# A change to a kernel

A Trainium2 kernel in raw Bass. Each change is traced through the code before it is run; then its result is given, and at the end why.

## The inputs

From the reference program:

~~~python
D_MODEL = 1024
BATCH = 1
SEQ = 128
DEPTH = 2
DEC_BATCH = 1
DEC_SEQ = 256
PAST_LEN = 128
GRID_W = 64
D_A = D_MODEL
CONV_A_WIDTH = 3
D_B = D_MODEL
CONV_B_WIDTH = 31
HEAD_DIM = 64
N_Q_HEADS = D_MODEL // HEAD_DIM
N_KV_HEADS = N_Q_HEADS // 4
KV_GROUP = N_Q_HEADS // N_KV_HEADS
D_Q = N_Q_HEADS * HEAD_DIM
D_KV = N_KV_HEADS * HEAD_DIM
Q_BLOCK = 128
ROPE_THETA = 10000.0
N_EXPERTS = 16
N_GROUPS = 4
EXPERTS_PER_GROUP = N_EXPERTS // N_GROUPS
TOPK_GROUPS = 1
TOP_K = 2
D_EXPERT = D_MODEL // 2
MOE_BLOCK = 128
N_BRANCHES = 3
SECTION_WIDTHS = (D_A, D_A, D_A, D_B, D_B, D_Q, D_KV, D_KV, N_BRANCHES * D_MODEL)
SPLIT_POINTS = tuple(int(s) for s in np.cumsum(SECTION_WIDTHS)[:-1])
IN_COLS = sum(SECTION_WIDTHS)
N_MOD = 6
DEEPNORM_ALPHA = (2 * DEPTH) ** 0.25
DEEPNORM_BETA = (8 * DEPTH) ** -0.25
LN_EPS = 1e-5
RMS_EPS = 1e-6
kernel_name = 'hybrid_diffusion_prefix_trunk_step'
~~~

The reference program's inputs, by name, type and shape:

~~~text
x_prompt: float32 [1, 128, 1024]
x_sample: float32 [1, 256, 1024]
c: float32 [1, 1024]
c_ctx: float32 [1024]
cache_k: float32 [1, 2, 128, 4, 64]
cache_v: float32 [1, 2, 128, 4, 64]
w_in: float32 [2, 1024, 9728]
conv_a_w: float32 [2, 3, 1024]
w_a_out: float32 [2, 1024, 1024]
conv_b_w: float32 [2, 31, 1024]
conv_b_b: float32 [2, 1024]
norm_b_g: float32 [2, 1024]
norm_b_b: float32 [2, 1024]
w_b_out: float32 [2, 1024, 1024]
q_norm_g: float32 [2, 64]
k_norm_g: float32 [2, 64]
w_c_out: float32 [2, 1024, 1024]
w_o: float32 [2, 1024, 1024]
w_ada: float32 [2, 1024, 6144]
b_ada: float32 [2, 6144]
ln_g: float32 [2, 2, 1024]
ln_b: float32 [2, 2, 1024]
w_router: float32 [1024, 16]
router_bias: float32 [16]
w_gate_up: float32 [2, 16, 1024, 1024]
w_down: float32 [2, 16, 512, 1024]
~~~

## The kernel

This version passes the check below. Parts that the changes do not touch are left out, as marked.

~~~python
import math
from contextlib import ExitStack
import numpy as np
import concourse.bass as bass
from concourse import mybir
F32 = mybir.dt.float32
F16 = mybir.dt.float16
I32 = mybir.dt.int32
ALU = mybir.AluOpType
ACT = mybir.ActivationFunctionType
AX = mybir.AxisListType
P = 128
BLK = 96
STAGES, SPLITS = 6, 3
PCOL = 256
WSCALE = 64.0
UNSCALE = 1.0 / WSCALE
HEAD = 64
GRID_W = 64
LN_EPS, RMS_EPS = 1e-5, 1e-6
CONVB, CONVA, CONVBB, NBG, NBB, LNG, LNB, BADA, QG, KG, NPAR = 0, 31, 34, 35, 36, 37, 39, 41, 47, 48, 49
def shape_constants():
    ident = np.eye(P, dtype=np.float32)
    mean_of_model = np.full((P, P), 1.0 / 1024, np.float32)
    head_mean = np.kron(np.eye(2), np.full((HEAD, HEAD), 1.0 / HEAD)).astype(np.float32)
    rot = np.zeros((P, P), np.float32)
    for d in range(P):
        if d % 32 < 16:
            rot[d, d + 16] = -1.0
        else:
            rot[d, d - 16] = 1.0
    half = 16
    freqs = np.power(np.float32(10000.0), -np.arange(half, dtype=np.float32) / np.float32(half)).astype(np.float32)
    token = np.arange(256)
    row, col = (token // GRID_W).astype(np.float32), (token % GRID_W).astype(np.float32)
    ang = np.zeros((P, 256), np.float32)
    for d in range(P):
        pos = row if d % 64 < 32 else col
        ang[d] = pos * freqs[d % 16]
    earlier = np.triu(np.ones((P, P), np.float32), 1) / 1024
    iota16 = np.tile(np.arange(16, dtype=np.float32), (P, 1))
    table = np.concatenate(
        [ident, mean_of_model, head_mean, rot.T, earlier, np.cos(ang), np.sin(ang), iota16], axis=1)
    return np.ascontiguousarray(table, np.float32), np.tile(np.arange(768), (P, 1)).astype(np.float16)
def section_panels():
    order = [("ada", j) for j in range(8)]
    order += [("bg", 0), ("bu", 0), ("bg", 1), ("bu", 1)]
    order += [("q", j) for j in range(4)] + [("k", 0), ("v", 0)]
    order += [("bg", 2), ("bu", 2), ("bg", 3), ("bu", 3)]
    for j in range(4):
        order += [("ac", j), ("ax", j), ("ab", j)]
    for j in range(4):
        order += [("ga", j), ("wa", j)]
    ada = iter(range(8, 24))
    for s in "cb":
        for j in range(4):
            order += [("g" + s, j), ("ada", next(ada)), ("w" + s, j), ("ada", next(ada))]
    order += [("o", j) for j in range(4)]
    return order
MIX = section_panels()
NMIX = len(MIX)
NEXP = 16
SLOT_STEP = 512
EXPERT_FIRST = (("gate", 0), ("up", 0), ("gate", 1), ("up", 1))
EXPERT_LOOP = (("gate", 0), ("down", 0), ("down", 1), ("up", 0), ("gate", 1), ("up", 1))
EXPERT_LAST = (("down", 0), ("down", 1))
EXPERT_PANELS = NEXP * 6
BANK = dict(gate=0, up=4, down=6)
NPANEL = NMIX + EXPERT_PANELS
COLS = dict(ab=0, ac=1024, ax=2048, bu=3072, bg=4096, q=5120, k=6144, v=6400, ga=6656, gb=7680, gc=8704)
TILES_OF = dict(ada=1, v=3)
RMS_AT = {MIX.index(k): range(2 * i, 2 * i + 2)
          for i, k in enumerate([("q", 1), ("q", 2), ("q", 3), ("k", 0), ("v", 0)])}
ROPE_AT = {MIX.index(("bg", 2)): range(0, 4), MIX.index(("bu", 2)): range(4, 5)}
ATT0 = MIX.index(("bg", 3))
NBATCH = 12
TILE0 = []
for _kind, _j in MIX:
    TILE0.append(TILE0[-1] + _n if TILE0 else 0)
    _n = TILES_OF.get(_kind, 2)
NTILE = TILE0[-1] + _n
BY_ACT = {"bg", "q", "k", "v", "ac", "ga", "gb", "gc"}
TILE_KIND = [k for k, _j in MIX for _ in range(TILES_OF.get(k, 2))]
NPROJ = 3
GRPS = ((0, slice(0, 128)), (1, slice(128, 384)))
def tiles_freed(upto, act):
    return sum((k in BY_ACT) == act for k in TILE_KIND[:upto])
def act_count(n, i):
    return tiles_freed(TILE0[n] + i + 1, True)
def dve_count(n, i):
    return tiles_freed(TILE0[n] + i + 1, False)
NT_ACT, NT_DVE = tiles_freed(NTILE, True), tiles_freed(NTILE, False)
NSMALL = 27
DVE_STEPS, ACT_STEPS, POOL_STEPS = 255, 8, 308
G_USERS = [MIX.index((k, j)) for k in ("bu", "wa", "wc", "wb") for j in range(4)]
POOL_CHUNKS = 5
_beside = [(MIX.index(("ac", 1)) + i, 5) for i in range(19)]
_taps = [(ch, t) for ch in range(POOL_CHUNKS, 8) for t in range(31)]
CONV_TAPS = {}
for _n, _k in _beside:
    CONV_TAPS[_n], _taps = _taps[:_k], _taps[_k:]
assert not _taps
SILU_AT = {MIX.index(("wc", 2)) + 1 + i: chs for i, chs in enumerate((range(0, 2), range(2, 6), range(6, 8)))}
LNB_AT = MIX.index(("wc", 1))
def build(nc, x_prompt, x_sample, c, c_ctx, cache_k, cache_v, w_in, conv_a_w, w_a_out, conv_b_w, conv_b_b,
          norm_b_g, norm_b_b, w_b_out, q_norm_g, k_norm_g, w_c_out, w_o, w_ada, b_ada, ln_g, ln_b,
          w_router, router_bias, w_gate_up, w_down, table, iota, y_prompt, y_sample, new_k, new_v):
    DEPTH = w_in.shape[0]
    ALPHA = float((2 * DEPTH) ** 0.25)
    ctx = ExitStack()
    with ctx:
        def sb(name, shape, dt=F32):
            return ctx.enter_context(nc.sbuf_tensor(name, shape, dt))
        def sem(name):
            return ctx.enter_context(nc.semaphore(name))
        stage = sb("stage", [P, STAGES, 2048])
        split = sb("split", [P, SPLITS, 2, 2048], F16)
        arena = sb("arena", [P, 31336])
        tab = sb("tab", [P, 5 * 128 + 512 + 16])
        ident, mean_mat, head_mat, rot_mat, earlier_mat = (tab[:, 128 * i:128 * i + 128] for i in range(5))
        cos_t, sin_t, iota16 = tab[:, 640:896], tab[:, 896:1152], tab[:, 1152:1168]
        params = sb("params", [P, DEPTH, 8 * NPAR])
        cur = sb("cur", [P, 8, NPAR])
        mod = sb("mod", [P, 6, 8, 2])
        cond_split = sb("cond_split", [P, 2, 8, 2], F16)
        wr = sb("wr", [P, 8, 16])
        rbias = sb("rbias", [P, 16])
        qg8 = sb("qg8", [P, 1])
        eps = sb("eps", [P, 3])
        std = sb("std", [P, 400])
        mx = sb("mx", [P, 48])
        rsum = sb("rsum", [P, 2, 48])
        slots_i = sb("slots_i", [1, 16], I32)
        PS = ctx.enter_context(nc.psum_tensor("PS", [P, 8, 512], F32))
        def region(at, *dims, dt=F32):
            n = math.prod(dims)
            words = n if dt == F32 else n // 2
            v = arena[:, at:at + words]
            if dt != F32:
                v = v.bitcast(dt)
            if len(dims) == 2:
                v = v.rearrange("p (a b) -> p a b", a=dims[0])
            if len(dims) == 3:
                v = v.rearrange("p (a b c) -> p a b c", a=dims[0], b=dims[1])
            return v
        X = region(0, 8, 384)
        H = region(3072, 2, 8, 384, dt=F16)
        BIN = region(6144, 8, 429)
        OPB = region(6144, 2, 8, 384, dt=F16)
        BACC = region(9576, 8, 399)
        OPA = region(12768, 2, 8, 384, dt=F16)
        Q = region(15840, 8, 384)
        SQB = region(15840, 8, 399)
        OPM = region(15840, 2, 8, 384, dt=F16)
        HF = region(19032, 8, 384)
        SQQ = region(19032, 8, 384)
        OPC = region(19032, 2, 8, 384, dt=F16)
        KC = region(22104, 256)
        SQK = region(22360, 2, 384)
        RT = region(23128, 2, 384)
        ROT = region(23896, 2, 256)
        PR = region(22104, 4, 384)
        PT = region(23640, 3, 4, 128)
        M = region(22104, 8, 384)
        KT = region(25176, 2, 512)
        KTS = region(26200, 2, 512)
        V = region(27224, 4, 256)
        AIN = region(28248, 2, 387)
        ACV = region(29024, 2, 385)
        G = region(29800, 2, 384)
        KOUT = region(30568, 256)
        Y = region(30568, 2, 384)
        H2 = region(3072, 8, 384)
        SQ = region(3072, 8, 384)
        GT = region(3072, 2, 512)
        HID = region(4096, 2, 4, 512, dt=F16)
        HTOK = region(6144, 2, 3, 1024, dt=F16)
        XG = region(9216, 2, 8, 896, dt=F16)
        YS = region(9216, 6, 1024)
        YT = region(16384, 8, 896)
        ONE = region(23552, 3, 768, dt=F16)
        GW = region(24704, 3, 768)
        SW = region(27008, 6, 384)
        SIG = region(29800, 2, 2, BLK)
        HF2 = region(6144, 2, BLK)
        sel_at = [30312]
        def small(*dims):
            n = math.prod(dims)
            sel_at[0] += n
            return region(sel_at[0] - n, *dims)
        LG = region(29800, 384)[0:16]
        score, sel, selm, one1, one2, picked, key = (small(3, 16) for _ in range(7))
        pair_hi, pair_lo, grp = small(2, 3, 4), small(2, 3, 4), small(4, 3, 4)
        top = small(3)
        scan = small(4, 16)
        slot = small(3, 16)
        pick_s, pick_w = small(2, 3), small(2, 3)
        gw_tmp = region(16384, 3, 768)
        iota768 = region(18688, 768, dt=F16)
        cond = region(16384, 3, 16)
        PROWS = region(6144, 1024)
        XTOK = region(12768, 3, 1024)
        OUT = region(12768, 3, 1024)
        landed = [sem(f"landed{i}") for i in range(STAGES)]
        hi_done = sem("hi_done")
        lo_done = sem("lo_done")
        panel_used = sem("panel_used")
        small_in = sem("small_in")
        pro_full, pro_free_act, pro_free_dve = sem("pro_full"), sem("pro_free_act"), sem("pro_free_dve")
        cond_sig, cond_ok = sem("cond_sig"), sem("cond_ok")
        tile_full, tile_act, tile_dve = sem("tile_full"), sem("tile_act"), sem("tile_dve")
        cur_ok, eps_ok = sem("cur_ok"), sem("eps_ok")
        h_f, h_hi, h_lo = sem("h_f"), sem("h_hi"), sem("h_lo")
# ... lines 214 to 248 left out
        def inc(ins, s):
            ins.then_inc(s, 1)
            counts[s.name] = counts.get(s.name, 0) + 1
            return ins
        PER = dict(tile_full=NTILE, tile_act=NT_ACT, tile_dve=NT_DVE, cur_ok=2, h_f=8, h_hi=8, h_lo=8,
                   pads=1, conv_b=POOL_CHUNKS, conv_dve=8 - POOL_CHUNKS, sq_qk=10, ck_full=1, ck_ok=1,
                   kn_full=1, kn_ok=1, rms_full=10, rms_std=10, qk_norm=10, rope_full=5, rope_ok=5, swap_ok=2,
                   s_full=48, s_max=48, p_exp=48, p_norm=48, pt_full=48, pt_act=24, pt_dve=24, o_full=12, o_hi=12,
# ... lines 257 to 260 left out
                   slot_ok=1, one_ok=3, gw_ok=3, xg_full=16, xg_hi=16, xg_lo=16, xg_pad=1, sw_full=6, sw_ok=6,
                   ys_full=12, ys_act=6, ys_dve=6, f_full=8, dve_step=DVE_STEPS, act_step=ACT_STEPS,
                   pool_step=POOL_STEPS)
        AHEAD = ("tile_dve", "z_ok", "x_ok", "o_full")
        def waiter(eng, layer):
            def wait(s, n):
                eng.wait_ge(s, layer * PER[s.name] + n + (s.name in AHEAD))
            return wait
        def stepper(eng, layer, s):
            k = [0]
            def step(ins):
                inc(ins, s)
                k[0] += 1
                eng.wait_ge(s, layer * PER[s.name] + k[0])
            return step
        def wait_z(wait, k, ch):
            if k == 0:
                wait(tile_dve, dve_count(MIX.index(("o", ch // 2)), ch % 2))
            else:
                wait(z_ok, ch + 1)
        def wait_conv(wait, ch):
            if ch < POOL_CHUNKS:
                wait(conv_b, ch + 1)
            else:
                wait(conv_dve, ch - POOL_CHUNKS + 1)
        def counter(eng, name):
            r = ctx.enter_context(eng.register(name))
            eng.reg_mov(r, 2)
            return r
        def load_slots(eng, ex):
            at = bass.ds(ex, 1) if not isinstance(ex, int) else slice(ex, ex + 1)
            return eng.value_load(slots_i[0:1, at], min_val=1, max_val=SLOT_STEP * 769)
        def unpack(eng, slots):
            why = "the table holds 512 * (0..768) + (1..384)"
            return (nc.s_assert_within(eng.snap(slots // SLOT_STEP), 0, 768, skip_runtime_bounds_check_because=why),
                    nc.s_assert_within(eng.snap(slots % SLOT_STEP), 1, 384, skip_runtime_bounds_check_because=why))
        def expert_panels(eng, held, panel):
            eng.reg_mov(held, load_slots(eng, 0))
            here = unpack(eng, eng.snap(held))
            for i, (kind, half) in enumerate(EXPERT_FIRST):
                panel(kind, half, NMIX + i, 0, 0, here)
            with eng.Fori(0, NEXP - 1) as ex:
# ... lines 303 to 305 left out
                ahead = unpack(eng, eng.snap(held))
                for i, (kind, half) in enumerate(EXPERT_LOOP):
                    if kind == "down":
                        panel(kind, half, NMIX + 4 + i, ex, ex, here)
                    else:
                        panel(kind, half, NMIX + 4 + i, ex, following, ahead)
            here = unpack(eng, eng.snap(held))
            for i, (kind, half) in enumerate(EXPERT_LAST):
                panel(kind, half, NPANEL - 2 + i, 0, NEXP - 1, here)
        def two(eng, n, kind, width):
            return PS[:, bass.ds(eng.snap(n % 2 + BANK[kind]), 1), 0:width]
        def block_at(eng, start, rel):
            at = eng.snap(start + rel)
            return nc.s_assert_within(at, 0, 768, skip_runtime_bounds_check_because="slots end at 768")
        def wait_iota(eng, layer):
            eng.wait_ge(iota_in, layer * 16 + 16)
        block = ctx.enter_context(nc.Block())
        @block.sync
        def _(sp):
            def panel_source(layer, kind, j):
                cols = slice(j * PCOL, (j + 1) * PCOL)
                if kind == "ada":
                    w = w_ada
                elif kind in ("wa", "wb", "wc", "o"):
                    w = dict(wa=w_a_out, wb=w_b_out, wc=w_c_out, o=w_o)[kind]
                else:
                    w = w_in
                    cols = slice(COLS[kind] + j * PCOL, COLS[kind] + (j + 1) * PCOL)
                return w[bass.ds(layer, 1), :, cols].rearrange("l (k p) n -> p (l k) n", p=P)
            with sp.Fori(0, DEPTH) as layer:
                base = layer * NPANEL
                for n, (kind, j) in enumerate(MIX):
                    src = panel_source(layer, kind, j)
                    sp.wait_ge(lo_done, base + n + 1)
# ... lines 340 to 343 left out
                def load(kind, half, at, loop, expert):
# ... lines 345 to 354 left out
                    sp.dma_start(stage[:, at % STAGES, :].rearrange("p (k n) -> p k n", k=k), src
                                 ).then_inc(landed[at % STAGES], 16)
                for i, (kind, half) in enumerate(EXPERT_FIRST):
                    load(kind, half, NMIX + i, 0, 0)
                with sp.Fori(0, NEXP - 1) as ex:
                    for i, (kind, half) in enumerate(EXPERT_LOOP):
                        load(kind, half, NMIX + 4 + i, ex, ex if kind == "down" else sp.snap(ex + 1))
                for i, (kind, half) in enumerate(EXPERT_LAST):
                    load(kind, half, NPANEL - 2 + i, 0, NEXP - 1)
        @block.gpsimd
        def _(pool):
            with pool.Fori(0, DEPTH) as layer:
                wait = waiter(pool, layer)
                step = stepper(pool, layer, pool_step)
                for ch in range(POOL_CHUNKS):
                    wait(tile_dve, dve_count(MIX.index(("bu", ch // 2)), ch % 2))
                    def tap(out, t):
                        return pool.tensor_tensor(out, BIN[:, ch, t:t + 399],
                                                  cur[:, ch, CONVB + t:CONVB + t + 1].broadcast_to([P, 399]), ALU.mult)
# ... lines 374 to 389 left out
        def _(act):
# ... lines 391 to 422 left out
            with act.Fori(0, DEPTH) as layer:
# ... lines 424 to 426 left out
                def hi(at, ex=0):
                    act.wait_ge(landed[at % STAGES], (layer * (NPANEL // STAGES) + ex + at // STAGES + 1) * 16)
                    if SPLITS <= at < NMIX + SPLITS:
                        old = at - SPLITS
                        wait(tile_full, TILE0[old] + TILES_OF.get(MIX[old][0], 2))
                    elif at < SPLITS:
                        act.wait_ge(panel_used, layer * EXPERT_PANELS + at + 1)
                    else:
                        act.wait_ge(panel_used, layer * EXPERT_PANELS + 6 * ex + at - NMIX + 1)
                    act.activation(split[:, at % SPLITS, 0, :], stage[:, at % STAGES, :], copy,
                                   scale=WSCALE).then_inc(hi_done, 1)
# ... lines 438 to 451 left out
                def evacuate(n, kind, j, i):
                    t = PS[:, (TILE0[n] + i) % NPROJ, 0:384]
                    ch = 2 * j + i
                    if kind in BY_ACT:
                        wait(tile_full, TILE0[n] + i + 1)
                    if kind in ("bg", "ga", "gc", "gb"):
                        q = ("bg", "ga", "gc", "gb").index(kind) * 4 + j
                        wait(tile_dve, dve_count(G_USERS[q - 1], i) if q else 0)
                        inc(act.activation(G[:, i, :], t, sigm, scale=UNSCALE), tile_act)
# ... lines 461 to 467 left out
                    elif kind == "v":
                        inc(act.activation(V[:, (0, 2, 3)[i], :], t[:, 0:256], copy, scale=UNSCALE), tile_act)
                    elif kind == "ac":
                        wait(pads, 1)
                        if j:
                            wait(tile_dve, dve_count(MIX.index(("ab", j - 1)), i))
                        act.activation(AIN[:, i, 1:129], t[:, 0:128], copy, scale=UNSCALE)
                        inc(act.activation(AIN[:, i, 130:386], t[:, 128:384], copy, scale=UNSCALE), tile_act)
# ... lines 476 to 482 left out
                hi(1)
                for n, (kind, j) in enumerate(MIX):
                    hi(n + 2)
                    b = n - ATT0
                    attend = 0 <= b < NBATCH
                    nk = 128 if b % 3 == 0 else 384
                    if (kind, j) == ("bg", 0):
                        for ch in range(8):
                            wait(h_f, ch + 1)
# ... lines 492 to 494 left out
                        act.dma_start(V[:, 1, :], cache_v[0, bass.ds(layer, 1)].rearrange("l s g d -> s (l g d)")
                                      ).then_inc(kv_in, 16)
                    if (kind, j) == ("ga", 0):
                        act.wait_ge(kv_out, layer * 32 + 32)
                    if attend:
# ... lines 500 to 519 left out
                    if n in RMS_AT:
# ... lines 521 to 524 left out
                        for i in RMS_AT[n]:
# ... lines 526 to 528 left out
                            inc(act.activation(RT[:, i % 2, :], PS[:, 4 + i % 4, 0:384], ACT.Sqrt, bias=eps[:, 1:2]),
                                rms_std)
                    if 0 in ROPE_AT.get(n, ()):
                        wait(kn_full, 1)
                        inc(act.activation(KOUT, PS[:, 3, 0:256], copy), kn_ok)
                        wait(kn_ok, 1)
                        act.dma_start(new_k[0, bass.ds(layer, 1)].rearrange("l s g d -> s (l g d)"), KOUT
                                      ).then_inc(kv_out, 16)
                        wait(tile_act, act_count(MIX.index(("v", 0)), 2))
                        act.dma_start(new_v[0, bass.ds(layer, 1)].rearrange("l s g d -> s (l g d)"), V[:, 0, :]
                                      ).then_inc(kv_out, 16)
                    if 4 in ROPE_AT.get(n, ()):
                        wait(rope_ok, 5)
                        wait(ck_ok, 1)
                        inc(act.activation(KTS[64:128], KT[0:64], copy), swap_ok)
                        inc(act.activation(KTS[0:64], KT[64:128], copy), swap_ok)
                    if n == LNB_AT:
                        for ch in range(8):
                            wait_conv(wait, ch)
                            inc(act.activation(SQB[:, ch, :], BACC[:, ch, :], square), sqb)
                    if n == LNB_AT + 2:
                        wait(lnb_full, 2)
                        inc(act.activation(std[:, 0:399], PS[:, 4, 0:399], square), lnb_msq)
                        wait(lnb_var, 1)
                        inc(act.activation(std[:, 0:399], std[:, 0:399], ACT.Sqrt, bias=eps[:, 2:3]), lnb_std)
                    if n in SILU_AT:
                        wait(lnb_norm, 1)
                        for ch in SILU_AT[n]:
                            gain, bias = cur[:, ch, NBG:NBG + 1], cur[:, ch, NBB:NBB + 1]
                            step(act.activation(SQB[:, ch, :], BACC[:, ch, :], sigm, scale=gain, bias=bias))
                            inc(act.activation(BACC[:, ch, :], BACC[:, ch, :], ident_f, scale=gain, bias=bias),
                                lnb_aff)
                        for ch in SILU_AT[n]:
                            wait(opb_f, ch + 1)
                            act.activation(OPB[:, 0, ch, 0:128], BACC[:, ch, 0:128], copy)
# ... lines 564 to 620 left out
        def _(dve):
# ... lines 622 to 645 left out
            with dve.Fori(0, DEPTH) as layer:
# ... lines 647 to 649 left out
                def lo(at, ex=0):
                    dve.wait_ge(hi_done, base + 6 * ex + at + 1)
                    dve.scalar_tensor_tensor(split[:, at % SPLITS, 1, :], stage[:, at % STAGES, :], WSCALE,
                                             split[:, at % SPLITS, 0, :], op0=ALU.mult, op1=ALU.subtract
                                             ).then_inc(lo_done, 1)
                def variance(width):
                    s = std[:, 0:width]
                    step(dve.scalar_tensor_tensor(s, s, -1.0, PS[:, 5, 0:width], op0=ALU.mult, op1=ALU.add))
                    return dve.tensor_scalar(s, s, 0.0, None, ALU.max)
                def layer_norm(k):
                    wait(ln_msq, k + 1)
                    step(dve.tensor_tensor(X, X, PS[:, 4, 0:384].unsqueeze(1).broadcast_to([P, 8, 384]), ALU.subtract))
                    wait(ln_full, 2 * k + 2)
                    inc(variance(384), ln_var)
                    wait(ln_std, k + 1)
                    step(dve.reciprocal(std[:, 0:384], std[:, 0:384]))
                    for ch in range(8):
                        inc(dve.tensor_tensor(X[:, ch, :], X[:, ch, :], std[:, 0:384], ALU.mult), ln_norm)
                def evacuate(n, kind, j, i):
# ... lines 669 to 672 left out
                    if kind == "ada":
# ... lines 674 to 684 left out
                        if j == 23:
                            step(dve.tensor_scalar(mod[:, s], mod[:, s], 1 / ALPHA, None, ALU.mult))
                    elif kind == "bu":
                        wait(tile_act, act_count(n - 1, i))
                        dve.scalar_tensor_tensor(BIN[:, ch, 15:143], t[:, 0:128], UNSCALE, G[:, i, 0:128],
# ... lines 690 to 716 left out
                    elif kind == "wa":
                        wait(tile_act, act_count(n - 1, i))
                        inc(dve.tensor_tensor(M[:, ch, :], t, G[:, i, :], ALU.mult), tile_dve)
                    elif kind in ("wc", "wb"):
                        wait(tile_act, act_count(n - 1, i))
                        inc(dve.tensor_tensor(Y[:, i, :], t, G[:, i, :], ALU.mult), tile_dve)
                        wait(tile_dve, dve_count(n, i))
                        ins = dve.tensor_tensor(M[:, ch, :], M[:, ch, :], Y[:, i, :], ALU.add)
                        if kind == "wc":
                            step(ins)
                        else:
                            inc(ins, m_ok)
                            wait(opm_hi, ch + 1)
                            inc(dve.scalar_tensor_tensor(OPM[:, 1, ch, :], M[:, ch, :], UNSCALE, OPM[:, 0, ch, :],
                                                         op0=ALU.mult, op1=ALU.subtract), opm_lo)
                    elif kind == "o":
                        for g, cols in GRPS:
                            ins = dve.scalar_tensor_tensor(X[:, ch, cols], t[:, cols], mod[:, 2, ch, g:g + 1],
                                                           X[:, ch, cols], op0=ALU.mult, op1=ALU.add)
                        inc(ins, tile_dve)
                wait(x_ok, 0)
                inc(dve.tensor_copy(cur[:].rearrange("p c r -> p (c r)"), params[:, bass.ds(layer, 1), :].rearrange(
                    "p l n -> p (l n)")), cur_ok)
                wait(cur_ok, 1)
                inc(dve.tensor_scalar(qg8[:], cur[:, 0, QG:QG + 1], HEAD ** -0.5, None, ALU.mult), cur_ok)
                lo(0)
                lo(1)
                for n, (kind, j) in enumerate(MIX):
                    lo(n + 2)
                    b = n - ATT0
                    attend = 0 <= b < NBATCH
                    nk = 128 if b % 3 == 0 else 384
                    if attend:
                        for i in range(4):
                            wait(s_full, 4 * b + i + 1)
                            inc(dve.tensor_reduce(mx[:, 4 * b + i:4 * b + i + 1], PS[:, 4 + i, 0:nk], AX.X, ALU.max,
                                                  negate=True), s_max)
                        for i in range(4):
                            at = slice(4 * b + i, 4 * b + i + 1)
                            wait(p_exp, 4 * b + i + 1)
                            step(dve.reciprocal(rsum[:, 1, at], rsum[:, 0, at]))
                            inc(dve.tensor_scalar(PR[:, i, 0:nk], PR[:, i, 0:nk], rsum[:, 1, at], None, ALU.mult),
                                p_norm)
                    for i in range(TILES_OF.get(kind, 2)):
                        evacuate(n, kind, j, i)
                        if attend and i == 0:
                            for h in (1, 3):
                                wait(pt_full, 4 * b + h + 1)
                                wait(o_full, b)
                                inc(dve.tensor_copy(PT[:, 0:nk // 128, h, :],
                                                    PS[:, 4 + h, 0:nk].rearrange("p (k q) -> p k q", q=128)), pt_dve)
                    if attend:
                        wait(o_hi, b + 1)
                        at = (slice(2 * (b // 3), 2 * (b // 3) + 2), slice((b % 3) * 128, (b % 3 + 1) * 128))
                        inc(dve.tensor_tensor(OPC[:, 1, at[0], at[1]], PS[:, 3, 0:256].rearrange("p (c q) -> p c q", c=2),
                                              OPC[:, 0, at[0], at[1]], ALU.subtract), o_lo)
                    for ch, tap in CONV_TAPS.get(n, ()):
                        if tap == 0:
                            wait(tile_dve, dve_count(MIX.index(("bu", ch // 2)), ch % 2))
                            step(dve.tensor_scalar(BACC[:, ch, :], BIN[:, ch, 0:399], cur[:, ch, CONVB:CONVB + 1],
                                                   cur[:, ch, CONVBB:CONVBB + 1], ALU.mult, ALU.add))
                            continue
                        ins = dve.scalar_tensor_tensor(BACC[:, ch, :], BIN[:, ch, tap:tap + 399],
                                                       cur[:, ch, CONVB + tap:CONVB + tap + 1], BACC[:, ch, :],
                                                       op0=ALU.mult, op1=ALU.add)
                        if tap < 30:
                            step(ins)
                        else:
                            inc(ins, conv_dve)
                    if (kind, j) == ("ada", 7):
                        for at in (slice(0, 15), slice(143, 158), slice(414, 429)):
                            dve.memset(BIN[:, :, at], 0.0)
                        for at in (slice(0, 1), slice(129, 130), slice(386, 387)):
                            ins = dve.memset(AIN[:, :, at], 0.0)
                        inc(ins, pads)
                        wait(pads, 1)
                        for ch in range(9):
                            if ch < 8:
                                for g, cols in GRPS:
                                    ins = dve.tensor_scalar(HF[:, ch, cols], X[:, ch, cols], mod[:, 1, ch, g:g + 1],
                                                            mod[:, 0, ch, g:g + 1], ALU.mult, ALU.add)
                                inc(ins, h_f)
                            if ch > 0:
                                wait(h_hi, ch)
                                inc(dve.tensor_tensor(H[:, 1, ch - 1, :], HF[:, ch - 1, :], H[:, 0, ch - 1, :],
                                                      ALU.subtract), h_lo)
                    if n in RMS_AT:
                        for i in RMS_AT[n]:
                            r = RT[:, i % 2, :]
                            wait(rms_std, i + 1)
                            step(dve.reciprocal(r, r))
                            if i < 8:
                                inc(dve.scalar_tensor_tensor(Q[:, i, :], Q[:, i, :], qg8[:, 0:1], r, op0=ALU.mult,
                                                             op1=ALU.mult), qk_norm)
                            else:
                                for k_at, r_at in ((slice(0, 128), slice(0, 128)), (slice(256, 512), slice(128, 384))):
                                    ins = dve.scalar_tensor_tensor(KT[:, i - 8, k_at], KT[:, i - 8, k_at],
                                                                   cur[:, 0, KG:KG + 1], r[:, r_at], op0=ALU.mult,
                                                                   op1=ALU.mult)
                                inc(ins, qk_norm)
                    if n in ROPE_AT:
                        cos2 = cos_t.unsqueeze(1).broadcast_to([P, 2, 256])
                        sin2 = sin_t.unsqueeze(1).broadcast_to([P, 2, 256])
                        for pr in ROPE_AT[n]:
                            v = Q[:, 2 * pr:2 * pr + 2, 128:384] if pr < 4 else KT[:, :, 256:512]
                            wait(rope_full, pr + 1)
                            step(dve.tensor_tensor(ROT, PS[:, 4 + pr % 4, :].rearrange("p (c t) -> p c t", c=2), sin2,
                                                   ALU.mult))
                            step(dve.tensor_tensor(v, v, cos2, ALU.mult))
                            inc(dve.tensor_tensor(v, v, ROT, ALU.add), rope_ok)
                            wait(rope_ok, pr + 1)
                    if n == LNB_AT + 2:
                        wait(lnb_msq, 1)
                        inc(variance(399), lnb_var)
                        wait(lnb_std, 1)
                        step(dve.reciprocal(std[:, 0:399], std[:, 0:399]))
                    if n == LNB_AT + 4:
                        step(dve.tensor_tensor(BACC, BACC, PS[:, 4, 0:399].unsqueeze(1).broadcast_to([P, 8, 399]),
                                               ALU.subtract))
                        inc(dve.tensor_tensor(BACC, BACC, std[:, 0:399].unsqueeze(1).broadcast_to([P, 8, 399]),
                                              ALU.mult), lnb_norm)
                    if n in SILU_AT:
                        for ch in SILU_AT[n]:
                            wait(lnb_aff, ch + 1)
                            inc(dve.tensor_tensor(BACC[:, ch, :], BACC[:, ch, :], SQB[:, ch, :], ALU.mult), opb_f)
                        for ch in SILU_AT[n]:
                            wait(opb_hi, ch + 1)
                            dve.tensor_tensor(OPB[:, 1, ch, 0:128], BACC[:, ch, 0:128], OPB[:, 0, ch, 0:128],
                                              ALU.subtract)
                            inc(dve.tensor_tensor(OPB[:, 1, ch, 128:384], BACC[:, ch, 143:399], OPB[:, 0, ch, 128:384],
                                                  ALU.subtract), opb_lo)
                layer_norm(0)
                for ch in range(8):
                    wait(x_ok, ch + 1)
                    for g, cols in GRPS:
                        ins = dve.tensor_scalar(H2[:, ch, cols], X[:, ch, cols], mod[:, 4, ch, g:g + 1],
                                                mod[:, 3, ch, g:g + 1], ALU.mult, ALU.add)
                    inc(ins, h2_ok)
                def first_of_max(x, out, n):
                    k = key[:, :, 0:n]
                    step(dve.tensor_reduce(top, x, AX.X, ALU.max))
                    step(dve.tensor_tensor(k, x, top.unsqueeze(2).broadcast_to([P, 3, n]), ALU.is_equal))
                    step(dve.scalar_tensor_tensor(k, k, -32.0, iota16[:, 0:n].unsqueeze(1).broadcast_to([P, 3, n]),
                                                  op0=ALU.mult, op1=ALU.add))
                    step(dve.tensor_reduce(top, k, AX.X, ALU.min))
                    step(dve.tensor_tensor(out, k, top.unsqueeze(2).broadcast_to([P, 3, n]), ALU.is_equal))
                wait(score_ok, 1)
                step(dve.tensor_tensor(sel, score, rbias[:].unsqueeze(1).broadcast_to([P, 3, 16]), ALU.add))
                four = sel.rearrange("p t (g e) -> p t g e", g=4)
                for h in range(2):
                    step(dve.tensor_tensor(pair_hi[:, h], four[:, :, :, 2 * h], four[:, :, :, 2 * h + 1], ALU.max))
                    step(dve.tensor_tensor(pair_lo[:, h], four[:, :, :, 2 * h], four[:, :, :, 2 * h + 1], ALU.min))
                step(dve.tensor_tensor(grp[:, 0], pair_hi[:, 0], pair_hi[:, 1], ALU.max))
                step(dve.tensor_tensor(grp[:, 1], pair_hi[:, 0], pair_hi[:, 1], ALU.min))
                step(dve.tensor_tensor(grp[:, 2], pair_lo[:, 0], pair_lo[:, 1], ALU.max))
                step(dve.tensor_tensor(grp[:, 1], grp[:, 1], grp[:, 2], ALU.max))
                step(dve.tensor_tensor(grp[:, 0], grp[:, 0], grp[:, 1], ALU.add))
                first_of_max(grp[:, 0], grp[:, 3], 4)
                step(dve.tensor_scalar(grp[:, 3], grp[:, 3], 1e30, -1e30, ALU.mult, ALU.add))
                step(dve.tensor_tensor(selm.rearrange("p t (g e) -> p t g e", g=4), four,
                                       grp[:, 3].unsqueeze(3).broadcast_to([P, 3, 4, 4]), ALU.add))
                first_of_max(selm, one1, 16)
                step(dve.scalar_tensor_tensor(selm, one1, -3e30, selm, op0=ALU.mult, op1=ALU.add))
                first_of_max(selm, one2, 16)
                inc(dve.tensor_tensor(picked, one1, one2, ALU.add), pick_ok)
                for h, one in enumerate((one1, one2)):
                    step(dve.tensor_tensor(sel, one, score, ALU.mult))
                    step(dve.tensor_reduce(pick_w[:, h], sel, AX.X, ALU.add))
                step(dve.tensor_tensor(top, pick_w[:, 0], pick_w[:, 1], ALU.add))
                step(dve.reciprocal(top, top))
                for h in range(2):
                    step(dve.tensor_tensor(pick_w[:, h], pick_w[:, h], top, ALU.mult))
                for i in range(6):
                    wait(ht_hi, i + 1)
                    at = slice((i % 2) * 512, (i % 2 + 1) * 512)
                    inc(dve.tensor_tensor(HTOK[:, 1, i // 2, at], PS[:, i, :], HTOK[:, 0, i // 2, at], ALU.subtract),
                        ht_lo)
                wait(rank_full, 1)
                step(dve.tensor_scalar(scan[:, 0], PS[:, 6, 48:64], 1024.0, None, ALU.mult))
                step(dve.tensor_copy(scan[:, 1], scan[:, 0]))
                a = 1
                for s in (1, 2, 4, 8):
                    dve.tensor_copy(scan[:, 3 - a, 0:s], scan[:, a, 0:s])
                    step(dve.tensor_tensor(scan[:, 3 - a, s:16], scan[:, a, s:16], scan[:, a, 0:16 - s], ALU.add))
                    a = 3 - a
                step(dve.tensor_tensor(scan[:, 3], scan[:, a], scan[:, 0], ALU.subtract))
                step(dve.scalar_tensor_tensor(slot, PS[:, 6, 0:48].rearrange("p (t e) -> p t e", t=3), 1024.0,
                                              scan[:, 3].unsqueeze(1).broadcast_to([P, 3, 16]), op0=ALU.mult,
                                              op1=ALU.add))
                for h, one in enumerate((one1, one2)):
                    step(dve.tensor_tensor(sel, one, slot, ALU.mult))
                    step(dve.tensor_reduce(pick_s[:, h], sel, AX.X, ALU.add))
                step(dve.tensor_scalar(scan[0:1, 0], scan[0:1, 0], 1.0, None, ALU.max))
                inc(dve.scalar_tensor_tensor(slots_i[0:1, :], scan[0:1, 3], float(SLOT_STEP), scan[0:1, 0],
                                             op0=ALU.mult, op1=ALU.add), slot_ok)
                wait_iota(dve, layer)
                for t in range(3):
                    step(dve.tensor_scalar(ONE[:, t, :], iota768, pick_s[:, 0, t:t + 1], None, ALU.is_equal))
                    inc(dve.scalar_tensor_tensor(ONE[:, t, :], iota768, pick_s[:, 1, t:t + 1], ONE[:, t, :],
                                                 op0=ALU.is_equal, op1=ALU.add), one_ok)
                inc(dve.memset(XG[:, :, :, 768:896], 0.0), xg_pad)
                for i in range(16):
                    at = slice((i % 2) * 384, (i % 2 + 1) * 384)
                    wait(xg_hi, i + 1)
                    inc(dve.tensor_tensor(XG[:, 1, i // 2, at], PS[:, i % 4, 0:384], XG[:, 0, i // 2, at],
                                          ALU.subtract), xg_lo)
                def panel(kind, half, at, loop, expert, slots):
                    cnt = slots[1]
                    if at < NPANEL - 2:
                        lo(at + 2, loop)
                    if kind == "gate":
                        with dve.Fori(0, cnt, BLK) as rel:
                            n = dve.snap(n_gate)
                            tile = two(dve, n, kind, 2 * BLK).rearrange("p b (c s) -> p (b c) s", c=2)
                            sig = SIG[:, bass.ds(dve.snap(n % 2), 1)].rearrange("p b c s -> p (b c) s")
                            dve.reg_add(n_gate, n_gate, 1)
                            now = dve.snap(n_gate)
                            dve.wait_ge(gate_sig, now)
                            dve.scalar_tensor_tensor(GT[:, :, bass.ds(rel, BLK)], tile, UNSCALE, sig, op0=ALU.mult,
                                                     op1=ALU.mult).then_inc(gate_free, 1)
                    if kind == "up":
                        with dve.Fori(0, cnt, BLK) as rel:
                            silus, before = dve.snap(n_gate), dve.snap(n_up)
                            tile = two(dve, before, kind, 2 * BLK).rearrange("p b (c s) -> p (b c) s", c=2)
                            done = dve.snap(n_up) * 2
                            dve.reg_add(n_up, n_up, 1)
                            now = dve.snap(n_up)
                            dve.wait_ge(gate_free, silus)
                            dve.wait_ge(up_free, before)
                            dve.wait_ge(up_full, now)
# ... lines 947 to 965 left out
        def _(pe):
# ... lines 967 to 988 left out
            with pe.Fori(0, DEPTH) as layer:
                wait = waiter(pe, layer)
                base = layer * NPANEL
                def products(out, pairs):
                    for x, (lhsT, rhs) in enumerate(pairs):
                        ins = pe.matmul(out, lhsT, rhs, start=(x == 0), stop=(x == len(pairs) - 1))
                    return ins
                def weights(at, k):
                    return [split[:, at % SPLITS, s, :].rearrange("p (k n) -> p k n", k=k) for s in range(2)]
                def three(w, x, chunks, cols):
                    out = []
                    for k in range(chunks):
                        out += [(w[0][:, k, cols], x(0, k)), (w[0][:, k, cols], x(1, k)), (w[1][:, k, cols], x(0, k))]
                    return out
                operand = dict(wa=OPA, wb=OPB, wc=OPC, o=OPM)
                operand_ready = dict(wa=(opa_lo, 8), wb=(opb_lo, 8), wc=(o_lo, 12), o=(opm_lo, 8))
                def project(n, kind, j, i):
                    q = TILE0[n] + i
# ... lines 1007 to 1025 left out
                    else:
                        if i == 0 and j == 0 and kind in operand_ready:
                            wait(*operand_ready[kind])
                        pairs = three(w, lambda s, k: x[:, s, k, :], 8, slice(i * P, (i + 1) * P))
                        if (kind, j, i) == ("bg", 0, 0):
                            for m, (lhsT, rhs) in enumerate(pairs):
                                if m % 3 == 0:
                                    wait(h_lo, m // 3 + 1)
# ... lines 1034 to 1037 left out
                def row_stats(k, source, squares, ready, sq_ready, full, width):
                    for ch in range(8):
                        ready(ch)
                        ins = pe.matmul(PS[:, 4, 0:width], mean_mat, source[:, ch, :], start=(ch == 0), stop=(ch == 7))
                    inc(ins, full)
                    for ch in range(8):
                        sq_ready(ch)
                        ins = pe.matmul(PS[:, 5, 0:width], mean_mat, squares[:, ch, :], start=(ch == 0), stop=(ch == 7))
                    inc(ins, full)
                def layer_norm(k):
                    row_stats(k, X, SQ, lambda ch: wait_z(wait, k, ch), lambda ch: wait(z_sq, 8 * k + ch + 1),
                              ln_full, 384)
                for n, (kind, j) in enumerate(MIX):
                    b = n - ATT0
                    attend = 0 <= b < NBATCH
                    g, t = b // 3, b % 3
                    nk = 128 if t == 0 else 384
                    keys = slice(0, 128) if t == 0 else slice(128, 512)
                    if attend:
                        for i in range(4):
# ... lines 1058 to 1064 left out
                            inc(pe.matmul(PS[:, 4 + i, 0:nk], Q[rows_of, 2 * g + i // 2, t * P:(t + 1) * P],
                                          kt[rows_of, g // 2, keys], start=True, stop=True), s_full)
                    if n == LNB_AT + 2:
                        row_stats(0, BACC, SQB, lambda ch: wait_conv(wait, ch), lambda ch: wait(sqb, ch + 1),
                                  lnb_full, 399)
# ... lines 1070 to 1094 left out
                    if n in RMS_AT:
# ... lines 1096 to 1100 left out
                        for i in RMS_AT[n]:
# ... lines 1102 to 1104 left out
                            inc(pe.matmul(PS[:, 4 + i % 4, 0:384], head_mat, SQQ[:, i, :] if i < 8 else SQK[:, i - 8, :],
                                          start=True, stop=True), rms_full)
                    if n in ROPE_AT:
                        if 0 in ROPE_AT[n]:
                            wait(qk_norm, 10)
                            wait(ck_ok, 1)
                            for ch in range(2):
                                ins = pe.transpose(PS[:, 3, ch * P:(ch + 1) * P], KT[:, ch, 0:P], ident)
                            inc(ins, kn_full)
                        for pr in ROPE_AT[n]:
                            if pr == 4:
                                wait(rope_ok, 1)
# ... lines 1117 to 1213 left out
_INS = ["x_prompt", "x_sample", "c", "c_ctx", "cache_k", "cache_v", "w_in", "conv_a_w", "w_a_out", "conv_b_w",
        "conv_b_b", "norm_b_g", "norm_b_b", "w_b_out", "q_norm_g", "k_norm_g", "w_c_out", "w_o", "w_ada", "b_ada",
        "ln_g", "ln_b", "w_router", "router_bias", "w_gate_up", "w_down"]
def kernel(**inputs):
# ... lines 1218 to 1222 left out
    for name in _INS + ["table", "iota"]:
        a = np.ascontiguousarray(inputs[name]) if name in inputs else dict(table=table, iota=iota)[name]
        arrays[f"in_{name}"] = a
        args[name] = nc.dram_tensor(f"in_{name}", a.shape, mybir.dt.from_np(a.dtype), kind="ExternalInput").ap()
# ... lines 1227 to 1229 left out
    for name, shape in outs:
        args[name] = nc.dram_tensor(name, shape, F32, kind="ExternalOutput").ap()
# ... lines 1232 to 1235 left out
~~~

## The check

Each version is built for the chip and then run in the instruction-level simulator with its race detector on. The run must end, and the outputs must be finite and agree with the reference within bounds. A version can fail by a data race, a semaphore race, a deadlock, NaN or inf, wrong values, a read of memory that it has not written, or a refusal by the build. The simulator fills memory that was never written with NaN and refuses most reads of bytes that still belong to an earlier tile.

## Change 1, to the kernel above

~~~diff
--- before.py
+++ after.py
@@ -71,8 +71,8 @@
 TILES_OF = dict(ada=1, v=3)
 RMS_AT = {MIX.index(k): range(2 * i, 2 * i + 2)
           for i, k in enumerate([("q", 1), ("q", 2), ("q", 3), ("k", 0), ("v", 0)])}
-ROPE_AT = {MIX.index(("bg", 2)): range(0, 4), MIX.index(("bu", 2)): range(4, 5)}
-ATT0 = MIX.index(("bg", 3))
+ROPE_AT = {MIX.index(("bu", 2)): range(0, 4), MIX.index(("bg", 3)): range(4, 5)}
+ATT0 = MIX.index(("bu", 3))
 NBATCH = 12
 TILE0 = []
 for _kind, _j in MIX:
@@ -91,16 +91,16 @@
     return tiles_freed(TILE0[n] + i + 1, False)
 NT_ACT, NT_DVE = tiles_freed(NTILE, True), tiles_freed(NTILE, False)
 NSMALL = 27
-DVE_STEPS, ACT_STEPS, POOL_STEPS = 255, 8, 308
+DVE_STEPS, ACT_STEPS, POOL_STEPS = 225, 8, 369
 G_USERS = [MIX.index((k, j)) for k in ("bu", "wa", "wc", "wb") for j in range(4)]
-POOL_CHUNKS = 5
-_beside = [(MIX.index(("ac", 1)) + i, 5) for i in range(19)]
+POOL_CHUNKS = 6
+_beside = [(MIX.index(("ga", 0)) + i, 5) for i in range(13)]
 _taps = [(ch, t) for ch in range(POOL_CHUNKS, 8) for t in range(31)]
 CONV_TAPS = {}
 for _n, _k in _beside:
     CONV_TAPS[_n], _taps = _taps[:_k], _taps[_k:]
 assert not _taps
-SILU_AT = {MIX.index(("wc", 2)) + 1 + i: chs for i, chs in enumerate((range(0, 2), range(2, 6), range(6, 8)))}
+SILU_AT = {MIX.index(("wc", 3)): range(0, 4), MIX.index(("gb", 0)): range(4, 8)}
 LNB_AT = MIX.index(("wc", 1))
 def build(nc, x_prompt, x_sample, c, c_ctx, cache_k, cache_v, w_in, conv_a_w, w_a_out, conv_b_w, conv_b_b,
           norm_b_g, norm_b_b, w_b_out, q_norm_g, k_norm_g, w_c_out, w_o, w_ada, b_ada, ln_g, ln_b,
@@ -830,9 +830,10 @@
                         inc(variance(399), lnb_var)
                         wait(lnb_std, 1)
                         step(dve.reciprocal(std[:, 0:399], std[:, 0:399]))
-                    if n == LNB_AT + 4:
+                    if n == MIX.index(("wc", 2)):
                         step(dve.tensor_tensor(BACC, BACC, PS[:, 4, 0:399].unsqueeze(1).broadcast_to([P, 8, 399]),
                                                ALU.subtract))
+                    if n == MIX.index(("gc", 3)):
                         inc(dve.tensor_tensor(BACC, BACC, std[:, 0:399].unsqueeze(1).broadcast_to([P, 8, 399]),
                                               ALU.mult), lnb_norm)
                     if n in SILU_AT:
~~~

### Trace

1. Hunks, in order.
- `ROPE_AT`: rope pairs 0-3 move from bg2 to bu2, pair 4 from bu2 to bg3. Touches PS banks 3-7, `ROT`, `KOUT`, `KTS`, `rope_full`, `rope_ok`, `kn_full`, `kn_ok`, `swap_ok`.
- `ATT0`: attention starts at bu3, not bg3. Touches `PR`, `PT`, `OPC`, banks 3-7.
- `DVE_STEPS` 255 to 225, `POOL_STEPS` 308 to 369: per-layer bases of `dve_step` and `pool_step`.
- `POOL_CHUNKS` 5 to 6: `conv_b`, `conv_dve`, BACC chunk 5 goes to Pool.
- `_beside`: 13 panels from ga0, 5 taps each.
- `SILU_AT`: chunks 0-3 at wc3, 4-7 at gb0.
- DVE normalisation: the subtract stays at wc2, the multiply (with `lnb_norm`) moves to gc3.

2. Indices of MIX by hand: ada 0-7, bg0 8, bu0 9, bg1 10, bu1 11, q 12-15, k 16, v 17, bg2 18, bu2 19, bg3 20, bu3 21, ac0 22, ax0 23, ab0 24, ..., ab3 33, ga0 34, wa0 35, ..., wa3 41, gc0 42, wc0 44, gc1 46, wc1 48, gc2 50, wc2 52, gc3 54, wc3 56, gb0 58, wb0 60, ..., o 74-77. `LNB_AT` = 48, so the old `LNB_AT + 4` = 52 is wc2: the subtract has not moved.

3. Rope at n = 19. Can something needed arrive later than before? PE waits `qk_norm` 10, produced by DVE at n = 13-17. DVE at 19 first evacuates bu2, which waits `tile_act` of panel 18, produced by ACT at 18. Then it waits `rope_full` 1-4 from PE's n = 19. Pairs 0-3 use banks 4-7, pair 4 bank 4 again behind `wait(rope_ok, 1)`. Pair 0 belongs to panel 19 and pair 4 to panel 20, so that wait names an earlier DVE event. No cycle there.

4. Pair 4 at n = 20, beside bg3, which ACT evacuates. ACT at 20: `hi(22)` needs `tile_full` through panel 19; the G write needs `tile_dve` of bu2 (DVE at 19); then `wait(rope_ok, 5)`. DVE at 20: `lo(22)` needs `hi(22)`, issued at the head of ACT's iteration; bg is not evacuated by DVE; then `rope_full` 5. PE at 20 needs the banks of the third-previous tiles: bg3 tile 0 takes bg2 tile 1's bank, bg3 tile 1 takes bu2 tile 0's, both freed at 18 and 19. Whether ACT evacuates before or after the swap is partly left out; in either order, what `rope_ok` 5 needs is PE's pair 4, which can at most sit behind PE's own panel 20, whose banks are already free. That closes.

5. Memory shared by rope and attention. `ROT` is words 23896-24408, inside `PT` 23640-25176. `PT` is first written for b = 0 at n = 21. DVE is past its own `wait(rope_ok, 5)` at 20, and so is ACT. `PR` (22104-23640) covers `KC`, `SQK`, `RT`; the RMS work ended at 17. The PE's guards before the first score matmul are left out in part, but `Q` and `KT` are counted by `rope_ok` and `swap_ok`, which keep their totals and still precede b = 0 in each engine's order.

6. Attention end: b = 0..11 lies at n = 21..32. The first trip is bu3: DVE reduces scores, normalises `PR`, then evacuates bu3, waiting on ACT's bg3 from 20. A middle trip, b = 5 at 26 (ax1), and the last at 32 (ax3) fall on kinds that hosted trips before. `M` (22104-25176) covers `PR` and `PT`; its first write is wa0 at 35, after DVE's `wait(o_hi, 12)` at 32, and that value requires the last `PS[:, 3]` product, hence the last reads of `PT`. `OPC` is complete at 32; wc0 is 44. `KOUT` shares words with `Y`, in the printed lines first written at 44; ACT's `act.wait_ge(kv_out, layer * 32 + 32)` stands at ga0, 34, and DVE's evacuation of wc0 waits on ACT's gc0.

7. Taps: chunks 6 and 7, 62 taps. 13 panels × 5 = 65 slots, so the assert holds. n = 34..45 take 60, n = 46 takes the last 2. Tap 30 of chunk 6 is list position 30, at n = 40; that of chunk 7 is position 61, at 46. ACT asks for them at 48. Input: `wait(tile_dve, dve_count(MIX.index(("bu", 3)), ...))`, from n = 21. All fine. `conv_dve` per layer is 8 − 6 = 2, two increments made.

8. DVE step count: each DVE chunk steps tap 0 and taps 1-29, 30 steps, and increments `conv_dve` at tap 30. One chunk less: 255 − 30 = 225. Splitting the normalisation keeps one step and one inc. Matches exactly. ACT still steps 8 chunks.

9. Pool: is 369 right? The loop body after `def tap` is left out. The change is +61 per chunk. A chunk of 31 products, 30 accumulating adds and a bias add is 62 operations, the last on `conv_b`: 61 steps. Then 308 = 5·61 + 3 and 369 = 6·61 + 3, a consistent remainder. The unseen lines cannot be confirmed, but the arithmetic fits. A mistake would stop the build, at the assert that compares `counts` with `PER`.

10. Pool chunk 5 data: reads `BIN[:, 5, t:t + 399]`, last trip t = 30 ends at 429, the row's width. It waits `dve_count(bu2, 1)`, which is chunk 5's writer; the pads were written earlier on DVE, and DVE waited `pads`. Nobody on DVE touches BACC chunk 5 until the subtract at 52. Does DVE know that Pool finished? ACT waits `conv_b` 6 at 48 before squaring, PE waits it again in `row_stats`, and DVE waits `lnb_msq`, behind `lnb_full` 2. Ordered. Reading `cur` and `BIN` through 399 elements is legal Pool work in SBUF, with no PSUM operand.

11. Gap between subtract (52) and multiply (54): `std` must survive. DVE's writers of `std` are layer_norm and the 50 block; ACT's at 50 is also done. PS bank 4 is read at 52 as before. The subtract is a `step`, waited, so the read at 54 is behind it. `lnb_norm` rises at 54, ACT waits it at 56.

12. SILU at n = 56: ACT has done `hi(58)` already, so DVE's `lo(58)` cannot block. DVE evacuates wc3, needing G from gc3 (54) and PE's panel 56, neither of which depends on SILU. Then chunk 0: ACT steps SQB, writes BACC, `lnb_aff`; DVE multiplies, `opb_f`; ACT writes OPB, DVE waits `opb_hi`. ACT's two inner loops run all four affines first, and DVE's loops match. At 58 the counts go 5..8 the same way. DVE has no gb0 tile to evacuate. PE's first need is `opb_lo` 8 at wb0, 60; nothing at 58 waits for panel 60.

13. Late SILU and overlays: `SQB` (15840-19032) covers `OPM` (15840-18912). Last SQB read is DVE at 58; OPM is written from wb0, n = 60, by ACT for a DVE `m_ok`, later in DVE's order. `OPB` (6144-9216) overlays `BIN`, whose reads end before `lnb_norm`.

14. Weighing: no fault was found on printed lines. The riskiest new access is Pool's chunk 5 of BACC, closed by `wait_conv` with `conv_b` 6 through ACT, PE and `lnb_msq`; next comes SQB at gb0 against OPM at wb0, closed by `inc(ins, m_ok)`. The residual doubt is the hidden Pool body behind 369. The forecast is a pass.

Verdict before the run: it passes the check (chance of passing: 90 in 100).

### Result

The version passed the check.

## Why change 1 passed

A near version deadlocked:

~~~text
DeadlockException: Deadlock detected!
simulate(): machine quiescent with 42 timeline(s) still parked — deadlock:
  core 0 I-11027: parked on SemWait { wait: SyncWait { sync_type: semaphore, id: 125, ant_name: Some("conv_dve"), wait_mode: sem_ge_reg, wait_value: None, wait_reg: Some("PE_tmp_8828") }, receive_overhead_ns: 29 }
  core 0 I-15247: parked on SemWait { wait: SyncWait { sync_type: semaphore, id: 107, ant_name: Some("lo_done"), wait_mode: sem_ge_reg, wait_value: None, wait_reg: Some("SP_tmp_500") }, receive_overhead_ns: 0 }
[cut]
~~~

From that version to this one:

~~~diff
--- before.py
+++ after.py
@@ -95,5 +95,5 @@
 G_USERS = [MIX.index((k, j)) for k in ("bu", "wa", "wc", "wb") for j in range(4)]
 POOL_CHUNKS = 6
-_beside = [(MIX.index(("ga", 0)) + i, 4) for i in range(16)]
+_beside = [(MIX.index(("ga", 0)) + i, 5) for i in range(13)]
 _taps = [(ch, t) for ch in range(POOL_CHUNKS, 8) for t in range(31)]
 CONV_TAPS = {}
~~~

The fragile place is the end of the DVE taps. At n = 48 (`LNB_AT`, wc1) ACT runs `wait_conv(wait, ch)` for all eight chunks, so it needs `conv_dve` 2. ACT calls `hi(n + 2)` at the head of each panel, and DVE calls `lo(n + 2)`, which waits for that `hi_done`, before its taps. The tap that gives `conv_dve` 2 must therefore come no later than DVE's panel 48.

With `(MIX.index(("ga", 0)) + i, 5) for i in range(13)`, panels 34 to 45 take 60 of the 62 taps and panel 46 the last two. The second increment is two panels ahead of ACT's wait.

The near version's 4 taps over 16 panels put 60 taps at 34 to 48 and the last two at 49. There DVE first meets `lo(51)`, which needs `hi(51)`. ACT issues that only at panel 49, after its wait at 48. ACT waits for DVE and DVE for ACT. PE reaches `row_stats` at n = 50 and parks on `conv_dve` (I-11027), and SP parks on `lo_done` (I-15247), as the message shows. The ACT and DVE entries are in the cut part, so that pair is derived from the code. The deciding rule comes from the code.

On a chip. No chip run of this version is shown, and a pass in the simulator leaves that open.

The trace in hindsight. The forecast was right. Step 7 decided it: the last taps at n = 46 and ACT's demand at 48. It did not say why 48 is a limit, namely that `lo(n + 2)` precedes the taps and needs ACT's `hi(n + 2)`.

Step 5 is false in "`PR` (22104-23640) covers `KC`, `SQK`, `RT`": `RT` is 23128-23896, so its last 256 words lie in `PT`. The RMS work is still over at 17, before `PT` is written at 21.

Step 9 rested on a guess about the left-out Pool body; the pass supports 369. Step 13 assumed ACT's `OPM` write, and steps 4 and 5 touched ACT and PE lines left out. The pass leaves no fault visible there in the simulator.

To carry over. When work is spread over the panels of a software pipeline, find the panel of its last signal and compare it with the panel where another engine first demands it. Include the head-of-panel waits, such as `lo(n + 2)` on `hi(n + 2)`, that the producer must pass before it gives the signal.
